# Two-layer transformer with differential attention, convolution, Fourier mixing and MLP

A Trainium2 kernel in Tile, and a series of changes to it. Each change is traced through the code, then its result is given.

The kernel runs two layers over 1024 image and 256 context tokens: input projections, four heads of differential attention, an output projection, an MLP and a closing normalisation. Most matmuls split each fp32 operand into float32r hi and lo parts, which `mm3` multiplies in three passes into PSUM tiles of tags `p3` and `p1`, two slots each. SBUF work tiles come from tag `s5` with 25 slots and `s4` with 20, while DRAM tiles carry Q, K, V and the mixer outputs `MT` between stages. Generators interleave side work: `mod_rest` advances between projection units, and attention runs a software pipeline in which `att_AV` and `att_fin` leave their second halves in `tails`. The framework derives waits from the order in which the code traces reads and writes.

## The inputs

The reference program's inputs, by name, type and shape:

~~~text
x: float32 [1, 1024, 1024]
c: float32 [1, 1024]
ctx: float32 [1, 256, 1024]
c_ctx: float32 [1024]
w_mod: float32 [2, 1024, 6144]
b_mod: float32 [2, 6144]
w_in: float32 [2, 1024, 2560]
diff_lambda: float32 [2, 4, 64]
subln_w: float32 [2, 128]
conv_w: float32 [2, 3, 256]
conv_b: float32 [2, 256]
w_out: float32 [2, 1024, 1024]
ln1_g: float32 [2, 1024]
ln1_b: float32 [2, 1024]
w_up: float32 [2, 1024, 4096]
w_down: float32 [2, 4096, 1024]
ln2_g: float32 [2, 1024]
ln2_b: float32 [2, 1024]
~~~

## The kernel

This version passes the check below. Parts that the changes do not touch are left out, as marked.

~~~python
import math
import numpy as np
import concourse.bacc as bacc
import concourse.bass as bass
import concourse.tile as tile
from concourse import mybir
from concourse.bass_utils import run_bass_kernel_spmd
F32 = mybir.dt.float32
F32R = mybir.dt.float32r
AF = mybir.ActivationFunctionType
ALU = mybir.AluOpType
AX = mybir.AxisListType
PSUM = bass.MemoryType.PSUM
DRAM = bass.MemoryType.DRAM
D = 1024
SEQ = 1024
CTX = 256
TOK = SEQ + CTX
DEPTH = 2
NH = 4
FF = 4096
KT = D // 128
NFF = FF // 128
ALPHA = (2 * DEPTH) ** 0.25
SCALE = 64 ** -0.5
LN_EPS = 1e-5
RMS_EPS = 1e-5
Q0, K0, U0, GB0, GC0, FB0 = 0, 4, 8, 10, 12, 14
REST = [(0, 2), (0, 3), (0, 4), (0, 5), (1, 0), (1, 1), (1, 2), (1, 3), (1, 4), (1, 5)]
NREST0 = 6
WQ = 2
BG = 4
SQ = 'scalar'
def host_layout(a):
    a = {k: np.asarray(v) for k, v in a.items()}
    xa = np.concatenate([a["x"][0], a["ctx"][0]], axis=0)
    o = {}
    o["xn"] = xa
    o["xT"] = xa.T.reshape(KT, 128, TOK)
    o["cT"] = np.stack([a["c"][0], a["c_ctx"]], 0).reshape(2, KT, 128).transpose(2, 1, 0)
    wm = a["w_mod"]
    o["wm01"] = wm[0][:, :2048].reshape(KT, 128, 2, KT, 128).transpose(3, 1, 0, 2, 4)
    o["wmr"] = np.stack([wm[l][:, c * D:(c + 1) * D].reshape(KT, 128, D).transpose(1, 0, 2)
                         for l, c in REST])
    o["bmc"] = a["b_mod"].reshape(2, 6, KT, 128).transpose(3, 0, 1, 2)
    o["bmr"] = a["b_mod"].reshape(2, 6, D)
    wi = a["w_in"]
    cols = [0, 128, 256, 384, 512, 640, 768, 896, 1536, 1664, 1792, 1920, 2048, 2176, 2304, 2432]
    o["wi"] = np.stack([np.stack([wi[l][:, c:c + 128].reshape(KT, 128, 128).transpose(1, 0, 2)
                                  for c in cols]) for l in range(2)])
    o["wv"] = wi[:, :, 1024:1536].reshape(2, KT, 128, 2, 256).transpose(0, 3, 2, 1, 4)
    o["wo"] = a["w_out"].reshape(2, KT, 128, D)
    o["wu"] = a["w_up"].reshape(2, KT, 128, NFF, 128).transpose(0, 3, 2, 1, 4)
    o["wd"] = a["w_down"].reshape(2, NFF, 128, D)
    cw = np.concatenate([a["conv_w"], a["conv_b"][:, None]], axis=1)
    o["cw"] = cw.reshape(2, 4, 2, 128).transpose(3, 0, 2, 1)
    ln = np.stack([a["ln1_g"], a["ln1_b"], a["ln2_g"], a["ln2_b"]], 1)
    o["lnr"] = ln
    o["lnc"] = ln.reshape(2, 4, KT, 128).transpose(3, 0, 1, 2)
    o["sub"] = a["subln_w"].T
    o["dl"] = a["diff_lambda"].reshape(1, 512)
    return {k: np.ascontiguousarray(v) for k, v in o.items()}
def const_arrays():
# ... lines 64 to 82 left out
    tc = (2 * np.arange(128)[None, :] + np.arange(2)[:, None]).reshape(-1)
    pc = 2 * np.pi * ((p[:, None] * tc[None]) % 256) / 256
    o["dc"] = np.concatenate([np.cos(ph) / 256, np.cos(pc) / 128], 1)
    o["ds"] = np.concatenate([np.sin(ph) / 256, np.sin(pc) / 128], 1)
    o["id"] = np.eye(128)
    o["f4"] = np.array([[1, 0], [0, 1], [1, 0], [0, 1]])
    return {k: np.ascontiguousarray(v.astype(np.float32)) for k, v in o.items()}
def chunks(n):
    out = []
    c = 0
    while c < n:
        out.append((c, min(512, n - c)))
        c += 512
    return out
class Prog:
    def __init__(self, nc, tc, a, out, pools):
        self.nc, self.tc, self.a, self.out = nc, tc, a, out
        self.cp, self.sp, self.pp, self.dp = pools
        self.n = 0
        self.wsrc, self.wrdy = [], []
        self.WQ = 2
        self.sq = getattr(nc, SQ)
        self.bg = []
    def nm(self, s):
        self.n += 1
        return f"{s}_{self.n}"
    def s5(self, dt=F32, shape=(128, 1280)):
        return self.sp.tile(list(shape), dt, tag="s5", bufs=self.N5, name=self.nm("a"))
    def s4(self, dt=F32, shape=(128, 1024)):
        return self.sp.tile(list(shape), dt, tag="s4", bufs=self.N4, name=self.nm("b"))
    def sm(self, shape, dt=F32, bufs=4, tag=None):
        tag = tag or "sm" + "x".join(map(str, shape))
        return self.cp.tile(list(shape), dt, tag=tag, bufs=bufs, name=self.nm("c"))
    def cst(self, shape, dt=F32):
        n = self.nm("k")
        return self.cp.tile(list(shape), dt, tag=n, bufs=1, name=n)
    def p3(self):
        t = self.pp.tile([128, 3, 512], F32, tag="p3", bufs=2, name=self.nm("p"))
        return t.rearrange("p a b -> p (a b)")
    def p1(self):
        return self.pp.tile([128, 512], F32, tag="p1", bufs=2, name=self.nm("q"))
    def dr(self, shape, dt=F32):
        n = self.nm("d")
        return self.dp.tile(list(shape), dt, tag=n, bufs=1, name=n)
    def load(self, dst, src):
        if dst.dtype == F32R:
            dst = dst.bitcast(F32)
        self.nc.sync.dma_start(dst, src)
    def store(self, dst, src):
        if src.dtype == F32R:
            src = src.bitcast(F32)
        self.sq.dma_start(dst, src)
    def lo(self, out, x, hi, eng=None):
        (eng or self.nc.vector).tensor_tensor(out, x, hi, op=ALU.subtract)
    def mm3(self, out, lh, ll, rh, rl, start, stop):
        mm = self.nc.tensor.matmul
        mm(out, lh, rh, start=start, stop=False)
        mm(out, lh, rl, start=False, stop=False)
        mm(out, ll, rh, start=False, stop=stop)
    def wq_push(self, src, shape, los=None):
        self.wsrc.append((src, shape, los))
    def wq_fill(self, depth):
        while self.wsrc and len(self.wrdy) < depth:
            src, shape, los = self.wsrc.pop(0)
            self.wrdy.append(self.wblock(src, shape, los=los))
    def wget(self):
        self.wq_fill(1)
        return self.wrdy.pop(0)
    def run_bg(self, n):
        while n > 0 and self.bg:
            try:
                n -= next(self.bg[0])
            except StopIteration:
                self.bg.pop(0)
    def flush_bg(self):
        while self.bg:
            self.run_bg(1)
    def setup(self):
        nc = self.nc
        self.ident = self.cst([128, 128])
        self.load(self.ident, self.a["id"])
        self.one = self.cst([128, 2])
        nc.vector.memset(self.one, 1.0)
        one = self.s4(F32, [128, 128])
        nc.vector.memset(one, 1.0)
        self.ones = self.cst([128, 128], F32R)
        nc.vector.tensor_copy(self.ones, one)
        self.mhalf = self.cst([128, 16])
        nc.vector.memset(self.mhalf, -0.5)
        self.cw = self.cst([128, 2, 2, 4])
        self.lnc = self.cst([128, 2, 4, KT])
        self.bmc = self.cst([128, 2, 6, KT])
        self.sub = self.cst([128, 2])
        for t, n in ((self.bmc, "bmc"), (self.cw, "cw"), (self.lnc, "lnc"), (self.sub, "sub")):
            self.load(t, self.a[n])
        self.modc = self.cst([128, 2, 6, 2, KT])
        c = self.cst([128, KT, 2])
        self.load(c, self.a["cT"])
        self.sT = self.cst([128, KT, 2])
        nc.scalar.activation(self.sT, c, AF.Exp, scale=-1.0)
        nc.vector.tensor_scalar(self.sT, self.sT, 1.0, None, op0=ALU.add)
        nc.vector.reciprocal(self.sT, self.sT)
        nc.vector.tensor_tensor(self.sT, self.sT, c, op=ALU.mult)
# ... lines 186 to 208 left out
    def mod_first(self, ct):
# ... lines 210 to 212 left out
        for kt in range(KT):
            for i in range(2):
                nc.tensor.matmul(ps[0:4, 0:256], self.sHL[:, kt], w[kt // 4][i][:, kt % 4],
                                 start=kt == 0 and i == 0, stop=kt == KT - 1 and i == 1)
        r = self.sm([4, 256], bufs=2)
        nc.scalar.copy(r, ps[0:4, 0:256])
        pt = self.p1()
        for i in range(2):
            nc.tensor.matmul(pt[:, 2 * i:2 * i + 2], r[:, 128 * i:128 * i + 128], self.fold4,
                             start=True, stop=True)
        for i in range(2):
            nc.vector.tensor_scalar(self.modc[:, 0, i, :, ct], pt[:, 2 * i:2 * i + 2],
                                    self.bmc[:, 0, i, ct:ct + 1], float(i), op0=ALU.add, op1=ALU.add)
    def mod_rest(self, idx):
        nc = self.nc
        l, ch = REST[idx]
        vecs = (0, 1) if (l == 0 or ch < 2) else (0,)
        acc = {v: self.s4() for v in vecs}
        vecs = vecs[::-1]
        for kt in range(KT):
            w = self.sp.tile([128, 1024], F32, tag="mw", bufs=2, name=self.nm("w"))
            self.load(w, self.a["wmr"][idx, :, kt])
            for v in vecs:
                s = self.sT[:, kt, v:v + 1]
                if kt == 0:
                    nc.gpsimd.tensor_scalar(acc[v], w, s, 0.0, op0=ALU.mult, op1=ALU.add)
                elif v == 1:
                    nc.vector.scalar_tensor_tensor(acc[v], w, s, acc[v], op0=ALU.mult, op1=ALU.add)
                else:
                    nc.scalar.mul(w, w, s)
                    nc.gpsimd.tensor_tensor(acc[v], w, acc[v], op=ALU.add)
            yield 1
        for v in vecs:
            hi = self.s4(F32R)
            lo = self.s4(F32R)
            nc.scalar.copy(hi, acc[v])
            self.lo(lo, acc[v], hi)
            yield 1
            if ch in (2, 5):
                row = self.s4(F32, [1, 1024])
                br = self.s4(F32, [1, 1024])
                self.load(br, self.a["bmr"][l, ch:ch + 1])
                for n in range(2):
                    ps = self.p1()
                    sl = slice(512 * n, 512 * n + 512)
                    nc.tensor.matmul(ps, self.ones, hi[:, sl], start=True, stop=False)
                    nc.tensor.matmul(ps, self.ones, lo[:, sl], start=False, stop=True)
                    nc.vector.tensor_tensor(row[:, sl], ps[0:1], br[:, sl], op=ALU.add)
                g = self.dr([1, 1024])
                self.store(g, row)
                self.grow[(l, ch, v)] = g
            else:
                ps = self.p1()
                for ct in range(KT):
                    sl = slice(128 * ct, 128 * ct + 128)
                    o = ps[:, 2 * ct:2 * ct + 2]
                    nc.tensor.matmul(o, hi[:, sl], self.ones[:, 0:2], start=True, stop=False)
                    nc.tensor.matmul(o, lo[:, sl], self.ones[:, 0:2], start=False, stop=True)
                pv = ps[:, 0:16].rearrange("p (k two) -> p k two", two=2)[:, :, 0]
                if ch in (1, 4):
                    nc.vector.scalar_tensor_tensor(self.modc[:, l, ch, v], pv, 1.0, self.bmc[:, l, ch],
                                                   op0=ALU.add, op1=ALU.add)
                else:
                    nc.vector.tensor_tensor(self.modc[:, l, ch, v], pv, self.bmc[:, l, ch], op=ALU.add)
            yield 0
    def fold(self, l, which, lc, ch, vecs):
        nc = self.nc
        A = self.cst([128, 2, KT])
        B = self.cst([128, 2, KT])
        for v in vecs:
            nc.vector.tensor_tensor(A[:, v], self.lnc[:, lc, which], self.modc[:, l, ch + 1, v], op=ALU.mult)
            nc.vector.tensor_tensor(B[:, v], self.lnc[:, lc, which + 1], self.modc[:, l, ch + 1, v], op=ALU.mult)
            nc.vector.tensor_tensor(B[:, v], B[:, v], self.modc[:, l, ch, v], op=ALU.add)
        return A, B
    def first_xmod(self):
        nc = self.nc
        X = []
# ... lines 290 to 292 left out
        def part(kt):
            for b in range(2):
                for c, w in chunks(TOK):
                    self.mm3(ps[b][:, c:c + w], W[b][0][:, kt], W[b][1][:, kt], X[kt][0][:, c:c + w],
                             X[kt][1][:, c:c + w], kt == 0, kt == KT - 1)
        for kt in range(KT):
# ... lines 299 to 305 left out
            lo = self.s5(F32R)
            nc.scalar.copy(hi, x)
            self.lo(lo, x, hi, nc.gpsimd)
            X.append((hi, lo))
            if kt == 1:
                W = [self.wget(), self.wget()]
# ... lines 312 to 314 left out
        part(KT - 1)
        return X, ps
    def wblock(self, src, shape, eng=None, los=None):
        raw = self.s4(F32, shape)
        self.load(raw, src)
        hi = self.s4(F32R, shape)
        lo = (los or self.s4)(F32R, shape)
        self.nc.scalar.copy(hi, raw)
        self.lo(lo, raw, hi, eng)
        return hi, lo
    def proj(self, X, n, bg=0):
        wh, wl = self.wget()
        self.wq_fill(self.WQ)
        ps = self.p3()
        for c, w in chunks(n):
            if bg:
                self.run_bg(1)
            for kt in range(KT):
                xh, xl = X[kt]
                self.mm3(ps[:, c:c + w], wh[:, kt], wl[:, kt], xh[:, c:c + w], xl[:, c:c + w],
                         kt == 0, kt == KT - 1)
        return ps
    def qk(self, ps, n, h, key):
        nc = self.nc
        x = self.s5()
        if key == "q":
            nc.scalar.mul(x[:, :n], ps[:, :n], SCALE)
        else:
            nc.scalar.copy(x[:, :n], ps[:, :n])
        sh = self.s4()
        nc.vector.stream_shuffle(sh, x[:, :SEQ], [i ^ 16 for i in range(32)])
        nc.gpsimd.tensor_tensor(x[:, :SEQ], x[:, :SEQ], self.rc, op=ALU.mult)
        nc.vector.tensor_tensor(sh, sh, self.rs, op=ALU.mult)
        nc.vector.tensor_tensor(x[:, :SEQ], x[:, :SEQ], sh, op=ALU.add)
        hi = self.s5(F32R)
        lo = self.s5(F32R)
        nc.scalar.copy(hi[:, :n], x[:, :n])
        self.lo(lo[:, :n], x[:, :n], hi[:, :n])
        dh = self.dr([128, TOK])
        dl = self.dr([128, TOK])
        self.store(dh[:, :n], hi[:, :n])
        self.store(dl[:, :n], lo[:, :n])
        self.qkd[(key, h)] = (dh, dl)
    def vproj(self, X, l, pair):
        nc = self.nc
        w = [self.wget(), self.wget()]
        self.wq_fill(self.WQ)
        for t in range(TOK // 128):
            ps = self.p1()
            sl = slice(128 * t, 128 * t + 128)
            for kt in range(KT):
                xh, xl = X[kt]
                wh, wl = w[kt // 4]
                self.mm3(ps[:, :256], xh[:, sl], xl[:, sl], wh[:, kt % 4], wl[:, kt % 4],
                         kt == 0, kt == KT - 1)
            if t % 2 == 0:
                v = self.s4(F32R, [128, 2, 2, 256])
            nc.scalar.copy(v[:, 0, t % 2], ps[:, :256])
            self.lo(v[:, 1, t % 2], ps[:, :256], v[:, 0, t % 2])
            if t % 2:
                for i in range(2):
                    self.store(self.Vd[pair][i][:, t - 1:t + 1], v[:, i])
            yield
    def mt_store(self, kt, hi, lo, n):
        g, i = self.MTG[kt]
        self.store(self.MT[g][0][i, :, :n], hi[:, :n])
        self.store(self.MT[g][1][i, :, :n], lo[:, :n])
    def mix_out(self, x, kt, n):
        hi = self.s5(F32R)
        lo = self.s5(F32R)
        self.nc.scalar.copy(hi[:, :n], x[:, :n])
        self.lo(lo[:, :n], x[:, :n], hi[:, :n])
        self.mt_store(kt, hi, lo, n)
    def conv_u(self, X, n):
        z = self.s5()
        ps = self.proj(X, n)
        self.nc.scalar.copy(z[:, :n], ps[:, :n])
        return z
    def conv_gc(self, X, l, b, n, z):
        nc = self.nc
        ps = self.proj(X, n)
        nc.vector.tensor_tensor(z[:, :n], ps[:, :n], z[:, :n], op=ALU.mult)
        y = self.s5()
        c = self.cw[:, l, b]
        nc.vector.tensor_scalar(y[:, :n], z[:, :n], c[:, 1:2], c[:, 3:4], op0=ALU.mult, op1=ALU.add)
        for s, e in ((0, SEQ), (SEQ, n)):
            if e > s:
                nc.vector.scalar_tensor_tensor(y[:, s + 1:e], z[:, s:e - 1], c[:, 0:1], y[:, s + 1:e],
                                               op0=ALU.mult, op1=ALU.add)
                nc.vector.scalar_tensor_tensor(y[:, s:e - 1], z[:, s + 1:e], c[:, 2:3], y[:, s:e - 1],
                                               op0=ALU.mult, op1=ALU.add)
        return y
    def conv_gb(self, X, b, n, y):
        ps = self.proj(X, n)
        self.nc.vector.tensor_tensor(y[:, :n], ps[:, :n], y[:, :n], op=ALU.mult)
        self.mix_out(y, 4 + b, n)
    def fourier1(self, PS, n):
# ... lines 412 to 414 left out
        for b in range(2):
# ... lines 416 to 420 left out
            R = self.s5(F32, [128, 10, 128])
# ... lines 422 to 445 left out
    def fourier2(self, n):
# ... lines 447 to 467 left out
        for b in range(2):
            hi, lo = comps[b]
            po = self.p3()
            for r0 in range(0, nr, 2):
# ... lines 472 to 480 left out
                for i in range(2):
                    sl = slice(128 * (r0 + i), 128 * (r0 + i) + 128)
                    for j in range(2):
                        c = slice(256 * i + 128 * j, 256 * i + 128 * j + 128)
                        self.mm3(po[:, sl], pm[:, 0, c], pm[:, 1, c], cs[j][0][:, sl], cs[j][1][:, sl],
                                 j == 0, j == 1)
            h, lw = self.s5(F32R), self.s5(F32R)
            for s, e, nn in ((0, SEQ, 8), (SEQ, n, 2)):
                if e > s:
                    pv = po[:, s:e].rearrange("p (r s) -> p r s", r=nn)
                    hv = h[:, s:e].rearrange("p (s r) -> p r s", r=nn)
                    lv = lw[:, s:e].rearrange("p (s r) -> p r s", r=nn)
                    nc.scalar.copy(hv, pv)
                    self.lo(lv, pv, hv)
            self.mt_store(6 + b, h, lw, n)
    def in_proj(self, X, l, PS=None):
        n = TOK if l == 0 else SEQ
        self.WQ = WQ
        self.qkd = {}
        self.Vd = [[self.dr([128, 10, 256]) for _ in range(2)] for _ in range(2)]
        self.MTG = {4: (0, 0), 5: (0, 1), 6: (0, 2), 7: (0, 3), 0: (1, 0), 1: (1, 1), 2: (1, 2), 3: (2, 0)}
        self.MT = [[self.dr([c, 128, TOK]) for _ in range(2)] for c in (4, 3, 1)]
        wi = self.a["wi"][l]
        self.bg = [self.mod_rest(i) for i in (range(NREST0) if l == 0 else range(NREST0, len(REST)))]
        units = ["f0", "f1", "k0", "q0", "v0", "u0", "c0", "g0", "k1", "q1", "u1", "c1", "g1",
                 "k2", "q2", "k3", "q3", "v1"]
        base = {"f": FB0, "k": K0, "q": Q0, "u": U0, "c": GC0, "g": GB0}
        if PS is not None:
            units = units[2:]
        for u in units:
            b = int(u[1])
            if u[0] == "v":
                for i in range(2):
                    self.wq_push(self.a["wv"][l, b, :, 4 * i:4 * i + 4], [128, 4, 256])
            else:
                self.wq_push(wi[base[u[0]] + b], [128, KT, 128])
        self.wq_fill(2)
        if PS is None:
            PS = []
        else:
            self.fourier1(PS, n)
        st = {}
        for u in units:
            b = int(u[1])
            if u[0] == "f":
                PS.append(self.proj(X, n))
                if b:
                    self.fourier1(PS, n)
            elif u[0] in "kq":
                if u == "k0":
                    self.rc = self.s4()
                    self.load(self.rc, self.a["rc"])
                    self.rs = self.s4()
                    self.load(self.rs, self.a["rs"])
                m = TOK if u[0] == "k" else n
                self.qk(self.proj(X, m), m, b, u[0])
            elif u == "v0":
                for _ in self.vproj(X, l, 0):
                    pass
                self.fourier2(n)
            elif u[0] == "u":
                st["z"] = self.conv_u(X, n)
            elif u[0] == "c":
                st["y"] = self.conv_gc(X, l, b, n, st["z"])
            elif u[0] == "g":
                self.conv_gb(X, b, n, st["y"])
            self.run_bg(BG if u != "v0" else 2 * BG)
        self.flush_bg()
        self.v1 = self.vproj(X, l, 1)
    def v_load(self, h):
        V = []
        for i in range(2):
            v = self.s5(F32R, [128, 10, 128])
            self.load(v, self.Vd[h // 2][i][:, :, 128 * (h % 2):128 * (h % 2) + 128])
            V.append(v)
        return V
    def head_load(self, h, l):
        n = TOK if l == 0 else SEQ
        qh, ql = self.qkd[("q", h)]
        kh, kl = self.qkd[("k", h)]
        Q, K = [], []
        for p in range(2):
            r = slice(64 * p, 64 * p + 64)
            q = self.s5(F32R)
            self.load(q[0:64, :n], qh[r, :n])
            self.load(q[64:128, :n], ql[r, :n])
            k = self.s5(F32R), self.s5(F32R)
            for i in range(2):
                self.load(k[0][64 * i:64 * i + 64], kh[r])
                self.load(k[1][64 * i:64 * i + 64], kl[r])
            Q.append(q)
            K.append(k)
        return Q, K
    def att_S(self, l, h, qb, keys, p, E, S, sums):
        nc = self.nc
        Q, K = self.heads[h]
# ... lines 577 to 589 left out
        nc.scalar.activation(e[:, :nkey], ps[:, :nkey], AF.Exp, bias=mx, accum_out=s)
        E.append(e)
        S.append(s)
    def att_mix(self, l, nkey, E, S):
        nc = self.nc
        cf = self.sm([128, 1], bufs=16)
        nc.vector.reciprocal(cf, S[1])
        nc.vector.scalar_tensor_tensor(cf, cf, self.nlam[:, l:l + 1], S[0], op0=ALU.mult, op1=ALU.mult)
        nc.gpsimd.tensor_scalar(E[1][:, :nkey], E[1][:, :nkey], cf, 0.0, op0=ALU.mult, op1=ALU.add)
        nc.gpsimd.tensor_tensor(E[0][:, :nkey], E[1][:, :nkey], E[0][:, :nkey], op=ALU.add)
    def att_T(self, nk, E, aT, b):
        nc = self.nc
        for g in range((nk + 3) // 4):
            w = min(4, nk - 4 * g)
            pt = self.p1().rearrange("p (a q) -> p a q", q=128)
            for i in range(w):
                c = 128 * (4 * g + i)
                nc.tensor.transpose(pt[:, i], E[0][:, c:c + 128], self.ident)
            ah, al = aT[g]
            bs = slice(128 * b, 128 * b + 128)
            nc.scalar.copy(ah[:, :w, bs], pt[:, :w])
            self.lo(al[:, :w, bs], pt[:, :w], ah[:, :w, bs])
    def att_AV(self, l, h, qb, keys, aT, oT, sums, m):
        nc = self.nc
        V = self.vh[h]
        nk = len(keys)
        po = self.p1()[:, :256]
        for i, kt in enumerate(keys):
            ah, al = aT[i // 4]
            self.mm3(po, V[0][:, kt], V[1][:, kt], ah[:, i % 4], al[:, i % 4], i == 0, i == nk - 1)
        o = oT[:, 128 * qb:128 * qb + 256]
        nc.scalar.copy(o, po)
        sq = self.s4(F32, [128, 256])
        nc.scalar.activation(sq, po, AF.Square)
        ms = m[:, qb:qb + 2]
        nc.vector.scalar_tensor_tensor(ms, sums[:, qb:qb + 2], RMS_EPS, sums[:, qb:qb + 2],
                                       op0=ALU.mult, op1=ALU.mult)
        yield
        ps = self.p1()
        for t in range(2):
            c = slice(128 * t, 128 * t + 128)
            nc.tensor.matmul(ps[:, 2 * t:2 * t + 2], sq[:, c], self.one, start=True, stop=True)
        pv = ps[:, 0:4].rearrange("p (t two) -> p t two", two=2)[:, :, 0]
        nc.vector.scalar_tensor_tensor(ms, pv, 1.0 / 128, ms, op0=ALU.mult, op1=ALU.add)
        if h == NH - 1:
            nc.gpsimd.tensor_tensor(ms, ms, self.mhalf[:, 0:2], op=ALU.pow)
    def att_fin(self, l, h, oT, m):
        nc = self.nc
        n = TOK if l == 0 else SEQ
        nb = n // 128
        nc.gpsimd.tensor_tensor(m[:, :nb], m[:, :nb], self.mhalf[:, :nb], op=ALU.pow)
        yield
        pt = self.p1()
        nc.tensor.transpose(pt[0:nb, 0:128], m[:, :nb], self.ident)
        mr = self.sm([10, 128], bufs=2)
        nc.vector.tensor_copy(mr[0:nb], pt[0:nb, 0:128])
        dm = self.dr([10, 128])
        self.store(dm[0:nb], mr[0:nb])
        mb = self.s5()
        self.load(mb[:, :n], dm.rearrange("a b -> (a b)")[None, :n].to_broadcast([128, n]))
        nc.vector.scalar_tensor_tensor(oT[:, :n], oT[:, :n], self.sub[:, l:l + 1], mb[:, :n],
                                       op0=ALU.mult, op1=ALU.mult)
        self.mix_out(oT, h, n)
    def att_last(self, l, oT, m):
        nc = self.nc
        n = TOK if l == 0 else SEQ
        hi, lo = self.last
        for c, w in chunks(n):
            pt = self.p1()
            for i in range(w // 128):
                t = c // 128 + i
# ... lines 661 to 668 left out
    def attention(self, l):
# ... lines 670 to 677 left out
        st = {}
        tails = []
        for kt in range(KT):
            self.wq_push(self.a["wo"][l, kt], [128, D], self.s5)
        self.heads = {0: self.head_load(0, l)}
        self.vh = {}
        def run_tails():
            for f in list(tails):
                try:
                    next(f)
                except StopIteration:
                    tails.remove(f)
        def v1(k):
            for _ in range(k):
                try:
                    next(self.v1)
                except StopIteration:
                    pass
        N = len(jobs)
        for i in range(N + 3):
            if i < N:
                h, qb, keys, b, first, last = jobs[i]
                if first:
                    st["h", h] = (self.s5(), self.sm([128, 10], bufs=3, tag="sums"),
                                  self.sm([128, 10], bufs=3, tag="mrow"))
                st[i] = E, S = [], []
                self.att_S(l, h, qb + b, keys, 0, E, S, st["h", h][1])
            if i < 2:
                v1(5)
                if i == 1:
                    v1(1)
                    self.vh[0] = self.v_load(0)
            if 0 < i <= N:
                self.att_mix(l, 128 * len(jobs[i - 1][2]), *st[i - 1])
            if i < N:
                self.att_S(l, h, qb + b, keys, 1, E, S, st["h", h][1])
                if qb == 2 and b == 1 and h + 1 < NH:
                    self.heads[h + 1] = self.head_load(h + 1, l)
                    self.vh[h + 1] = self.v_load(h + 1)
                if h == NH - 1 and qb == 4:
                    self.wq_fill(4 if b == 0 else 8)
            run_tails()
            k = i - 2
            if 0 <= k < N:
                h, qb, keys, b, first, last = jobs[k]
                nk = len(keys)
                if b == 0:
                    st["aT", h, qb] = [(self.s4(F32R, [128, 4, 256]), self.s4(F32R, [128, 4, 256]))
                                       for _ in range((nk + 3) // 4)]
                self.att_T(nk, st.pop(k)[0], st["aT", h, qb], b)
            k = i - 3
            if 0 <= k < N:
                h, qb, keys, b, first, last = jobs[k]
                if b == 1:
                    tails.append(self.att_AV(l, h, qb, keys, st.pop(("aT", h, qb)), *st["h", h]))
                    next(tails[-1])
                if h and qb == 0 and b == 1:
                    tails.append(self.att_fin(l, h - 1, st["h", h - 1][0], st["h", h - 1][2]))
                    next(tails[-1])
        self.wq_fill(8)
        self.tails = tails
        oT, _, m = st["h", NH - 1]
        self.last = self.s5(F32R), self.s5(F32R)
        self.fin = self.att_last(l, oT, m)
    def layernorm(self, y):
        nc = self.nc
        st = self.sm([128, 2, 6], bufs=3)
        for i in range(2):
            nc.vector.bn_stats(st[:, i], y[:, 512 * i:512 * i + 512])
        mv = self.sm([128, 2], bufs=4, tag="mv")
        nc.vector.bn_aggr(mv, st)
        r = self.sm([128, 1], bufs=16)
        nc.vector.tensor_scalar(r, mv[:, 1:2], LN_EPS, None, op0=ALU.add)
        nc.gpsimd.tensor_tensor(r, r, self.mhalf[:, 0:1], op=ALU.pow)
        nc.vector.tensor_scalar(y, y, mv[:, 0:1], r, op0=ALU.subtract, op1=ALU.mult)
    def bcast(self, ap):
        t = self.s4()
        self.load(t, ap.to_broadcast([128, D]))
        return t
# ... lines 757 to 783 left out
    def out_proj(self, l):
        nc = self.nc
        n = TOK if l == 0 else SEQ
        T = n // 128
        W = [self.wget() for kt in range(KT)]
        A, B = self.fold(l, 0, l, 3, (0, 1) if l == 0 else (0,))
# ... lines 790 to 796 left out
        def step(k=1):
            for _ in range(k):
                if work:
                    try:
                        next(work[0])
                    except StopIteration:
                        work.pop(0)
                        step()
        def mload(t):
            sl = slice(128 * t, 128 * t + 128)
            ld[t] = (self.s4(F32R, [128, KT, 128]), self.s4(F32R, [128, KT, 128]), self.p3())
            for g, k0, k1 in ((0, 4, 8), (1, 0, 3)):
                for i in range(2):
                    self.load(ld[t][i][:, k0:k1], self.MT[g][i][:, :, sl].rearrange("k p t -> p k t"))
        order = (4, 5, 6, 7, 0, 1, 2, 3)
        def mms(t, c, part=3):
            mh, ml, ps = ld[t]
            sl = slice(128 * t, 128 * t + 128)
            for i, kt in enumerate(order):
                if (i < 7 and part & 1) or (i == 7 and part & 2):
                    lh, ll = (mh[:, kt], ml[:, kt]) if i < 7 else (self.last[0][:, sl], self.last[1][:, sl])
                    self.mm3(ps[:, c:c + 512], lh, ll, W[kt][0][:, c:c + 512],
                             W[kt][1][:, c:c + 512], i == 0, i == KT - 1)
# ... lines 820 to 864 left out
    def up(self, X2, l, f, n):
        nc = self.nc
        ps = self.proj(X2, n)
        r = self.s5()
        nc.scalar.activation(r[:, :n], ps[:, :n], AF.Relu)
        hi, lo = self.s5(F32R), self.s5(F32R)
        nc.scalar.activation(hi[:, :n], r[:, :n], AF.Square)
        nc.gpsimd.tensor_tensor(r[:, :n], r[:, :n], r[:, :n], op=ALU.mult)
        self.lo(lo[:, :n], r[:, :n], hi[:, :n])
        return hi, lo
    def down(self, l, j, H, n, post=None, W=None, step=None):
        nc = self.nc
        if W is None:
            W = {0: [self.wget() for i in range(2)]}
            W[1] = W[0]
        self.wq_fill(2)
        for t in range(n // 128):
# ... lines 882 to 884 left out
            for c in (0, 512):
                ps = self.p1()
                for i in range(2):
                    hh, hl = H[i]
                    wh, wl = W[int(t >= 8)][i]
                    self.mm3(ps, hh[:, sl], hl[:, sl], wh[:, c:c + 512], wl[:, c:c + 512], i == 0, i == 1)
                a = self.acc[t][:, c:c + 512]
                if j == 0:
                    nc.scalar.copy(a, ps)
                else:
                    nc.vector.tensor_tensor(a, ps, a, op=ALU.add)
                if step:
                    step()
            if post:
                post(t)
    def mlp(self, X2, l):
        nc = self.nc
        n = TOK if l == 0 else SEQ
        self.acc = []
        self.WQ = 2
        H = {}
        seq = [("u", 0), ("u", 1), ("u", 2)]
        J = NFF // 2
        for j in range(J):
            seq.append(("d", j))
            seq += [("u", f) for f in (2 * j + 3, 2 * j + 4) if f < NFF]
        for k, i in seq:
            if k == "u":
                self.wq_push(self.a["wu"][l, i], [128, KT, 128])
            elif i < J - 1:
                for e in range(2):
                    self.wq_push(self.a["wd"][l, 2 * i + e], [128, D])
        self.wq_fill(2)
        self.gs = {}
        def fold_res(t):
            v = int(t >= 8)
            if v not in self.gs:
                self.gs[v] = self.bcast(self.grow[(l, 5, v)])
            xr = self.s4()
            self.load(xr, self.X2d[t])
            y = self.acc[t]
            nc.gpsimd.tensor_tensor(y, y, self.gs[v], op=ALU.mult)
            nc.vector.scalar_tensor_tensor(y, xr, ALPHA, y, op0=ALU.mult, op1=ALU.add)
        for k, i in seq:
            if k == "u":
                H[i] = self.up(X2, l, i, n)
            elif i < J - 1:
                self.down(l, i, (H.pop(2 * i), H.pop(2 * i + 1)), n, post=fold_res if i == J - 2 else None)
        self.lastH = (H.pop(NFF - 2), H.pop(NFF - 1))
    def finish(self, l):
        nc = self.nc
        n = TOK if l == 0 else SEQ
        T = n // 128
        last = l == DEPTH - 1
        W = {}
        for v in range(2 if n > SEQ else 1):
            W[v] = []
            for i in range(2):
                raw = self.s4()
                self.load(raw, self.a["wd"][l, NFF - 2 + i])
                nc.gpsimd.tensor_tensor(raw, raw, self.gs[v], op=ALU.mult)
                al = self.s5 if v else self.s4
                hi, lo = al(F32R, [128, D]), al(F32R, [128, D])
                nc.scalar.copy(hi, raw)
                self.lo(lo, raw, hi)
                W[v].append((hi, lo))
        lg = self.bcast(self.a["lnr"][l, 2:3])
        lb = self.bcast(self.a["lnr"][l, 3:4])
        X = []
        if not last:
            A, B = self.fold(l + 1, 2, l, 0, (0, 1))
# ... lines 956 to 958 left out
        def step(k=1):
            for _ in range(k):
                if work:
                    try:
                        next(work[0])
                    except StopIteration:
                        work.pop(0)
                        step()
        def resid(t, eng):
            y = ys[t]
            v = int(t >= 8)
            if last or v == 0:
# ... lines 971 to 975 left out
                else:
                    d = self.dr([128, D])
                    self.store(d, xr)
                    xres[t] = d
        def pair(t):
            if not X:
                X.extend((self.s5(F32R), self.s5(F32R)) for _ in range(KT))
            yield from self.to_T([ys[t], ys[t + 1]], A, B, int(t >= 8), X, 128 * t)
            for i in range(2):
                resid(t + i, nc.gpsimd)
                ys.pop(t + i)
            yield
        def post(t):
            y = self.acc[t]
            self.layernorm(y)
            ys[t] = y
            if last:
                resid(t, nc.vector if t == T - 1 else nc.gpsimd)
            elif t % 2:
                work.append(pair(t - 1))
        self.down(l, NFF // 2 - 1, self.lastH, n, post=post, W=W, step=step)
        while work:
            step()
        self.xres = xres
        return X
def build(nc, a, out, upto=99):
    Prog.N5, Prog.N4 = 25, 20
    with tile.TileContext(nc, schedule_with_timeline_sim=True) as tc:
        with tc.tile_pool(name="cp", bufs=1) as cp, tc.tile_pool(name="sp", bufs=1) as sp, \
             tc.tile_pool(name="pp", bufs=1, space=PSUM) as pp, \
             tc.tile_pool(name="dp", bufs=1, space=DRAM) as dp:
            P = Prog(nc, tc, a, out, (cp, sp, pp, dp))
            P.setup()
            P.lam()
            P.xres = {t: a["xn"][128 * t:128 * t + 128] for t in range(10)}
            X, PS = P.first_xmod()
            step = 0
            for l in range(DEPTH):
                for f in (lambda: P.in_proj(X, l, PS if l == 0 else None), lambda: P.attention(l), lambda: P.out_proj(l),
                          lambda: P.mlp(X2, l), lambda: P.finish(l)):
                    if step >= upto:
                        return P
                    r = f()
                    if step % 5 == 2:
                        X2 = r
                    if step % 5 == 4:
                        X = r
                    step += 1
    return P
def kernel(**inputs):
    arr = host_layout(inputs)
    arr.update(const_arrays())
    nc = bacc.Bacc("TRN2", target_bir_lowering=False, num_devices=1, dynamic_dma_scratch_size=1024)
    a = {k: nc.dram_tensor(k, list(v.shape), F32, kind="ExternalInput").ap() for k, v in arr.items()}
    out = nc.dram_tensor("out", [SEQ, D], F32, kind="ExternalOutput").ap()
    build(nc, a, out)
    r = run_bass_kernel_spmd(nc, [arr], core_ids=[0])
    return np.asarray(r.results[0]["out"]).reshape(1, SEQ, D)
~~~

## The check

Each version is built for the chip and then run in the instruction-level simulator with its race detector on. The run must end, and the outputs must be finite and agree with the reference within bounds. A version can fail by a data race (a PSUM bank conflict among them), a semaphore race, a deadlock, NaN or inf, wrong values, a read of memory that it has not written, or a refusal by the build. The simulator fills memory that was never written with NaN and refuses most reads of bytes that still belong to an earlier tile. Tile gives a tile its slot at its first write; tiles of one tag take their slots in the order in which the code first writes them, while other ready work may be reordered; a deadlock over slots is found when the kernel is built.

## Change 1, to the kernel above

~~~diff
--- before.py
+++ after.py
@@ -30,6 +30,8 @@
 NREST0 = 6
 WQ = 2
 BG = 4
+SLICES = (2, 4, 7)
+LAG = 2
 SQ = 'scalar'
 def host_layout(a):
     a = {k: np.asarray(v) for k, v in a.items()}
@@ -368,12 +370,12 @@
                 self.mm3(ps[:, :256], xh[:, sl], xl[:, sl], wh[:, kt % 4], wl[:, kt % 4],
                          kt == 0, kt == KT - 1)
             if t % 2 == 0:
-                v = self.s4(F32R, [128, 2, 2, 256])
-            nc.scalar.copy(v[:, 0, t % 2], ps[:, :256])
-            self.lo(v[:, 1, t % 2], ps[:, :256], v[:, 0, t % 2])
+                v = self.s4(F32, [128, 2, 256])
             if t % 2:
-                for i in range(2):
-                    self.store(self.Vd[pair][i][:, t - 1:t + 1], v[:, i])
+                nc.vector.tensor_copy(v[:, 1], ps[:, :256])
+                self.store(self.Vd[pair][:, t - 1:t + 1], v)
+            else:
+                nc.scalar.copy(v[:, 0], ps[:, :256])
             yield
     def mt_store(self, kt, hi, lo, n):
         g, i = self.MTG[kt]
@@ -497,7 +499,7 @@
         n = TOK if l == 0 else SEQ
         self.WQ = WQ
         self.qkd = {}
-        self.Vd = [[self.dr([128, 10, 256]) for _ in range(2)] for _ in range(2)]
+        self.Vd = [self.dr([128, 10, 256]) for _ in range(2)]
         self.MTG = {4: (0, 0), 5: (0, 1), 6: (0, 2), 7: (0, 3), 0: (1, 0), 1: (1, 1), 2: (1, 2), 3: (2, 0)}
         self.MT = [[self.dr([c, 128, TOK]) for _ in range(2)] for c in (4, 3, 1)]
         wi = self.a["wi"][l]
@@ -548,12 +550,9 @@
         self.flush_bg()
         self.v1 = self.vproj(X, l, 1)
     def v_load(self, h):
-        V = []
-        for i in range(2):
-            v = self.s5(F32R, [128, 10, 128])
-            self.load(v, self.Vd[h // 2][i][:, :, 128 * (h % 2):128 * (h % 2) + 128])
-            V.append(v)
-        return V
+        v = self.s5(F32, [128, 10, 128])
+        self.load(v, self.Vd[h // 2][:, :, 128 * (h % 2):128 * (h % 2) + 128])
+        return v
     def head_load(self, h, l):
         n = TOK if l == 0 else SEQ
         qh, ql = self.qkd[("q", h)]
@@ -605,18 +604,21 @@
             for i in range(w):
                 c = 128 * (4 * g + i)
                 nc.tensor.transpose(pt[:, i], E[0][:, c:c + 128], self.ident)
-            ah, al = aT[g]
             bs = slice(128 * b, 128 * b + 128)
-            nc.scalar.copy(ah[:, :w, bs], pt[:, :w])
-            self.lo(al[:, :w, bs], pt[:, :w], ah[:, :w, bs])
+            if g == 1:
+                nc.vector.tensor_copy(aT[g][:, :w, bs], pt[:, :w])
+            else:
+                nc.scalar.copy(aT[g][:, :w, bs], pt[:, :w])
+            yield
     def att_AV(self, l, h, qb, keys, aT, oT, sums, m):
         nc = self.nc
         V = self.vh[h]
         nk = len(keys)
         po = self.p1()[:, :256]
         for i, kt in enumerate(keys):
-            ah, al = aT[i // 4]
-            self.mm3(po, V[0][:, kt], V[1][:, kt], ah[:, i % 4], al[:, i % 4], i == 0, i == nk - 1)
+            nc.tensor.matmul(po, V[:, kt], aT[i // 4][:, i % 4], start=i == 0, stop=i == nk - 1)
+            if i in SLICES and i < nk - 1:
+                yield
         o = oT[:, 128 * qb:128 * qb + 256]
         nc.scalar.copy(o, po)
         sq = self.s4(F32, [128, 256])
@@ -694,7 +696,15 @@
                 except StopIteration:
                     pass
         N = len(jobs)
-        for i in range(N + 3):
+        none = iter(())
+        avq = []
+        def av():
+            if avq:
+                try:
+                    next(avq[0])
+                except StopIteration:
+                    avq.pop(0)
+        for i in range(N + LAG + 1):
             if i < N:
                 h, qb, keys, b, first, last = jobs[i]
                 if first:
@@ -707,6 +717,7 @@
                 if i == 1:
                     v1(1)
                     self.vh[0] = self.v_load(0)
+            av()
             if 0 < i <= N:
                 self.att_mix(l, 128 * len(jobs[i - 1][2]), *st[i - 1])
             if i < N:
@@ -716,24 +727,30 @@
                     self.vh[h + 1] = self.v_load(h + 1)
                 if h == NH - 1 and qb == 4:
                     self.wq_fill(4 if b == 0 else 8)
-            run_tails()
-            k = i - 2
+            k = i - LAG
+            T = none
             if 0 <= k < N:
                 h, qb, keys, b, first, last = jobs[k]
                 nk = len(keys)
                 if b == 0:
-                    st["aT", h, qb] = [(self.s4(F32R, [128, 4, 256]), self.s4(F32R, [128, 4, 256]))
-                                       for _ in range((nk + 3) // 4)]
-                self.att_T(nk, st.pop(k)[0], st["aT", h, qb], b)
-            k = i - 3
-            if 0 <= k < N:
-                h, qb, keys, b, first, last = jobs[k]
-                if b == 1:
-                    tails.append(self.att_AV(l, h, qb, keys, st.pop(("aT", h, qb)), *st["h", h]))
-                    next(tails[-1])
-                if h and qb == 0 and b == 1:
-                    tails.append(self.att_fin(l, h - 1, st["h", h - 1][0], st["h", h - 1][2]))
-                    next(tails[-1])
+                    st["aT", h, qb] = [self.s4(F32, [128, 4, 256]) for _ in range((nk + 3) // 4)]
+                T = self.att_T(nk, st.pop(k)[0], st["aT", h, qb], b)
+            next(T, None)
+            av()
+            for _ in T:
+                pass
+            run_tails()
+            if 0 <= k < N and b == 1:
+                def whole(l=l, h=h, qb=qb, keys=keys, fin=(h and qb == 0)):
+                    g = self.att_AV(l, h, qb, keys, st.pop(("aT", h, qb)), *st["h", h])
+                    yield from g
+                    if fin:
+                        f = self.att_fin(l, h - 1, st["h", h - 1][0], st["h", h - 1][2])
+                        next(f)
+                        tails.append(f)
+                avq.append(whole())
+        while avq:
+            av()
         self.wq_fill(8)
         self.tails = tails
         oT, _, m = st["h", NH - 1]
~~~

The change keeps V and aT as single F32 tiles instead of hi/lo pairs, and spreads att_AV over iterations through avq and av(). Two things are to be checked: whether the aT tiles held by pending whole() generators fit the s4 slots beside those wq_fill(8) takes, and whether att_fin reads m only after every att_AV of that head has written its columns.

With ten key tiles `att_AV` yields three times inside its loop and once after `ms`, so a `whole()` takes five `next` calls to retire. `av()` runs four times per pair of jobs. In layer 1 the first of sixteen pairs is queued in iteration 3; iterations 4 to 32 make 58 calls, so iteration 33 opens with the fourth step of the twelfth pair. That step ends its matmuls, freeing its own `aT`, and first writes `sq`. Head 3's four pairs hold 4 x 3 = 12 `aT` tiles, and `wq_fill(8)` holds eight `wo` hi tiles: all 20 slots.

`sq` waits. The `ps` matmul needs `sq`; the thirteenth pair's `po` follows `ps` in `p1`'s order, so no `aT` is released. `mms` reads the `wo` tiles beside `mload`'s later `s4` tiles. The circle is closed.

`avq` is first in, first out, so `att_fin` finds `m` complete. Head 2's `att_fin` stops at its `yield` in the final drain, a second fault, but slots are settled in the build, before any run.

Verdict: it deadlocks.

Result: the version deadlocked.

~~~text
DeadlockException: Deadlock detected!
Tile b_2774_16507 (needed by I-16508, InstActivation from kernel.py::625) is waiting for a slot of tag 's4' of pool 'sp' (bufs=20); all of that tag's slots are held by b_2265_14438, b_2268_14444, b_2669_16137, b_2670_16138, b_2671_16139, b_2703_16260, b_2706_16266, b_2708_16270, b_2709_16271, b_2710_16272, b_2725_16327, b_2728_16333, b_2731_16339, b_2734_16345, b_2747_16398, b_2748_16399, b_2749_16400, b_2768_16482, b_2769_16483, b_2770_16484.
If the tiles on a line above must be live at the same time, raise bufs= for their tag or give some of them another tag.
  line 1048, in kernel: build(nc, a, out)
  line 1020, in build: with tile.TileContext(nc, schedule_with_timeline_sim=True) as tc:
~~~

## Change 2, to the kernel above

This one passes the check and is taken as given; a later change starts from it.

~~~diff
--- before.py
+++ after.py
@@ -131,7 +131,7 @@
     def store(self, dst, src):
         if src.dtype == F32R:
             src = src.bitcast(F32)
-        self.sq.dma_start(dst, src)
+        self.nc.sync.dma_start(dst, src)
     def lo(self, out, x, hi, eng=None):
         (eng or self.nc.vector).tensor_tensor(out, x, hi, op=ALU.subtract)
     def mm3(self, out, lh, ll, rh, rl, start, stop):
@@ -149,11 +149,12 @@
         self.wq_fill(1)
         return self.wrdy.pop(0)
     def run_bg(self, n):
-        while n > 0 and self.bg:
-            try:
-                n -= next(self.bg[0])
-            except StopIteration:
-                self.bg.pop(0)
+        for _ in range(n):
+            if self.bg:
+                try:
+                    next(self.bg[0])
+                except StopIteration:
+                    self.bg.pop(0)
     def flush_bg(self):
         while self.bg:
             self.run_bg(1)
~~~

## Change 3, on top of change 2

This one passes the check and is taken as given; some later changes start from it.

~~~diff
--- before.py
+++ after.py
@@ -28,9 +28,7 @@
 Q0, K0, U0, GB0, GC0, FB0 = 0, 4, 8, 10, 12, 14
 REST = [(0, 2), (0, 3), (0, 4), (0, 5), (1, 0), (1, 1), (1, 2), (1, 3), (1, 4), (1, 5)]
 NREST0 = 6
-WQ = 2
-BG = 4
-SQ = 'scalar'
+HP = 400
 def host_layout(a):
     a = {k: np.asarray(v) for k, v in a.items()}
     xa = np.concatenate([a["x"][0], a["ctx"][0]], axis=0)
@@ -100,8 +98,6 @@
         self.cp, self.sp, self.pp, self.dp = pools
         self.n = 0
         self.wsrc, self.wrdy = [], []
-        self.WQ = 2
-        self.sq = getattr(nc, SQ)
         self.bg = []
     def nm(self, s):
         self.n += 1
@@ -162,9 +158,7 @@
         nc = self.nc
         self.ident = self.cst([128, 128])
         self.load(self.ident, self.a["id"])
-        self.one = self.cst([128, 2])
-        nc.vector.memset(self.one, 1.0)
-        one = self.s4(F32, [128, 128])
+        one = self.cst([128, 128])
         nc.vector.memset(one, 1.0)
         self.ones = self.cst([128, 128], F32R)
         nc.vector.tensor_copy(self.ones, one)
@@ -231,7 +225,7 @@
         acc = {v: self.s4() for v in vecs}
         vecs = vecs[::-1]
         for kt in range(KT):
-            w = self.sp.tile([128, 1024], F32, tag="mw", bufs=2, name=self.nm("w"))
+            w = self.s4()
             self.load(w, self.a["wmr"][idx, :, kt])
             for v in vecs:
                 s = self.sT[:, kt, v:v + 1]
@@ -275,7 +269,7 @@
                                                    op0=ALU.add, op1=ALU.add)
                 else:
                     nc.vector.tensor_tensor(self.modc[:, l, ch, v], pv, self.bmc[:, l, ch], op=ALU.add)
-            yield 0
+            yield
     def fold(self, l, which, lc, ch, vecs):
         nc = self.nc
         A = self.cst([128, 2, KT])
@@ -323,13 +317,11 @@
         self.nc.scalar.copy(hi, raw)
         self.lo(lo, raw, hi, eng)
         return hi, lo
-    def proj(self, X, n, bg=0):
+    def proj(self, X, n):
         wh, wl = self.wget()
-        self.wq_fill(self.WQ)
+        self.wq_fill(2)
         ps = self.p3()
         for c, w in chunks(n):
-            if bg:
-                self.run_bg(1)
             for kt in range(KT):
                 xh, xl = X[kt]
                 self.mm3(ps[:, c:c + w], wh[:, kt], wl[:, kt], xh[:, c:c + w], xl[:, c:c + w],
@@ -359,7 +351,7 @@
     def vproj(self, X, l, pair):
         nc = self.nc
         w = [self.wget(), self.wget()]
-        self.wq_fill(self.WQ)
+        self.wq_fill(2)
         for t in range(TOK // 128):
             ps = self.p1()
             sl = slice(128 * t, 128 * t + 128)
@@ -496,7 +488,6 @@
             self.mt_store(6 + b, h, lw, n)
     def in_proj(self, X, l, PS=None):
         n = TOK if l == 0 else SEQ
-        self.WQ = WQ
         self.qkd = {}
         self.Vd = [[self.dr([128, 10, 256]) for _ in range(2)] for _ in range(2)]
         self.MTG = {4: (0, 0), 5: (0, 1), 6: (0, 2), 7: (0, 3), 0: (1, 0), 1: (1, 1), 2: (1, 2), 3: (2, 0)}
@@ -545,7 +536,7 @@
                 st["y"] = self.conv_gc(X, l, b, n, st["z"])
             elif u[0] == "g":
                 self.conv_gb(X, b, n, st["y"])
-            self.run_bg(BG if u != "v0" else 2 * BG)
+            self.run_bg(5 if l == 0 else 3)
         self.flush_bg()
         self.v1 = self.vproj(X, l, 1)
     def v_load(self, h):
@@ -621,7 +612,10 @@
         o = oT[:, 128 * qb:128 * qb + 256]
         nc.scalar.copy(o, po)
         sq = self.s4(F32, [128, 256])
-        nc.scalar.activation(sq, po, AF.Square)
+        nc.gpsimd.tensor_tensor(sq, o, o, op=ALU.mult)
+        sh = self.s4(F32R, [128, 2, 256])
+        nc.gpsimd.tensor_scalar(sh[:, 0], sq, 1.0, 0.0, op0=ALU.mult, op1=ALU.add)
+        self.lo(sh[:, 1], sq, sh[:, 0], nc.gpsimd)
         ms = m[:, qb:qb + 2]
         nc.vector.scalar_tensor_tensor(ms, sums[:, qb:qb + 2], RMS_EPS, sums[:, qb:qb + 2],
                                        op0=ALU.mult, op1=ALU.mult)
@@ -629,17 +623,15 @@
         ps = self.p1()
         for t in range(2):
             c = slice(128 * t, 128 * t + 128)
-            nc.tensor.matmul(ps[:, 2 * t:2 * t + 2], sq[:, c], self.one, start=True, stop=True)
+            for i in range(2):
+                nc.tensor.matmul(ps[:, 2 * t:2 * t + 2], sh[:, i, c], self.ones[:, 0:2], start=i == 0, stop=i == 1)
         pv = ps[:, 0:4].rearrange("p (t two) -> p t two", two=2)[:, :, 0]
         nc.vector.scalar_tensor_tensor(ms, pv, 1.0 / 128, ms, op0=ALU.mult, op1=ALU.add)
-        if h == NH - 1:
-            nc.gpsimd.tensor_tensor(ms, ms, self.mhalf[:, 0:2], op=ALU.pow)
+        nc.gpsimd.tensor_tensor(ms, ms, self.mhalf[:, 0:2], op=ALU.pow)
     def att_fin(self, l, h, oT, m):
         nc = self.nc
         n = TOK if l == 0 else SEQ
         nb = n // 128
-        nc.gpsimd.tensor_tensor(m[:, :nb], m[:, :nb], self.mhalf[:, :nb], op=ALU.pow)
-        yield
         pt = self.p1()
         nc.tensor.transpose(pt[0:nb, 0:128], m[:, :nb], self.ident)
         mr = self.sm([10, 128], bufs=2)
@@ -733,8 +725,7 @@
                     tails.append(self.att_AV(l, h, qb, keys, st.pop(("aT", h, qb)), *st["h", h]))
                     next(tails[-1])
                 if h and qb == 0 and b == 1:
-                    tails.append(self.att_fin(l, h - 1, st["h", h - 1][0], st["h", h - 1][2]))
-                    next(tails[-1])
+                    self.att_fin(l, h - 1, st["h", h - 1][0], st["h", h - 1][2])
         self.wq_fill(8)
         self.tails = tails
         oT, _, m = st["h", NH - 1]
@@ -902,7 +893,6 @@
         nc = self.nc
         n = TOK if l == 0 else SEQ
         self.acc = []
-        self.WQ = 2
         H = {}
         seq = [("u", 0), ("u", 1), ("u", 2)]
         J = NFF // 2
@@ -944,8 +934,7 @@
                 raw = self.s4()
                 self.load(raw, self.a["wd"][l, NFF - 2 + i])
                 nc.gpsimd.tensor_tensor(raw, raw, self.gs[v], op=ALU.mult)
-                al = self.s5 if v else self.s4
-                hi, lo = al(F32R, [128, D]), al(F32R, [128, D])
+                hi, lo = self.s4(F32R), self.s4(F32R)
                 nc.scalar.copy(hi, raw)
                 self.lo(lo, raw, hi)
                 W[v].append((hi, lo))
@@ -1000,7 +989,7 @@
         self.xres = xres
         return X
 def build(nc, a, out, upto=99):
-    Prog.N5, Prog.N4 = 25, 20
+    Prog.N5, Prog.N4 = 25, 21
     with tile.TileContext(nc, schedule_with_timeline_sim=True) as tc:
         with tc.tile_pool(name="cp", bufs=1) as cp, tc.tile_pool(name="sp", bufs=1) as sp, \
              tc.tile_pool(name="pp", bufs=1, space=PSUM) as pp, \
~~~

## Change 4, on top of change 3

~~~diff
--- before.py
+++ after.py
@@ -234,15 +234,15 @@
                 elif v == 1:
                     nc.vector.scalar_tensor_tensor(acc[v], w, s, acc[v], op0=ALU.mult, op1=ALU.add)
                 else:
-                    nc.scalar.mul(w, w, s)
+                    nc.gpsimd.tensor_scalar(w, w, s, 0.0, op0=ALU.mult, op1=ALU.add)
                     nc.gpsimd.tensor_tensor(acc[v], w, acc[v], op=ALU.add)
-            yield 1
+            yield
         for v in vecs:
             hi = self.s4(F32R)
             lo = self.s4(F32R)
             nc.scalar.copy(hi, acc[v])
             self.lo(lo, acc[v], hi)
-            yield 1
+            yield
             if ch in (2, 5):
                 row = self.s4(F32, [1, 1024])
                 br = self.s4(F32, [1, 1024])
@@ -632,6 +632,8 @@
         nc = self.nc
         n = TOK if l == 0 else SEQ
         nb = n // 128
+        nc.gpsimd.tensor_tensor(m[:, :nb], m[:, :nb], self.mhalf[:, :nb], op=ALU.pow)
+        yield
         pt = self.p1()
         nc.tensor.transpose(pt[0:nb, 0:128], m[:, :nb], self.ident)
         mr = self.sm([10, 128], bufs=2)
@@ -725,7 +727,8 @@
                     tails.append(self.att_AV(l, h, qb, keys, st.pop(("aT", h, qb)), *st["h", h]))
                     next(tails[-1])
                 if h and qb == 0 and b == 1:
-                    self.att_fin(l, h - 1, st["h", h - 1][0], st["h", h - 1][2])
+                    tails.append(self.att_fin(l, h - 1, st["h", h - 1][0], st["h", h - 1][2]))
+                    next(tails[-1])
         self.wq_fill(8)
         self.tails = tails
         oT, _, m = st["h", NH - 1]
~~~

The change moves the scaling of w in mod_rest to gpsimd, replaces `yield 1` by a bare `yield`, and makes att_fin a generator that applies pow to m before its transpose. Two things are to be checked: whether run_bg accepts a yielded None, and whether each column of m is raised to -0.5 exactly once between att_AV and the transpose.

`run_bg` in the version it starts from is `for _ in range(n)` around a bare `next(self.bg[0])`. The yielded value is discarded and only `StopIteration` pops a generator, so None serves as well as 1, also under `flush_bg`. The gpsimd scaling of `w` follows the `v == 1` read, because `vecs` is reversed, and precedes the addition into `acc[v]`.

`att_AV` closes with `nc.gpsimd.tensor_tensor(ms, ms, self.mhalf[:, 0:2], op=ALU.pow)`, with no condition on the head. When `att_fin` is started for head `h - 1`, `run_tails` has resumed every pair of that head, so each column of `m` already holds x^-0.5. The added line in `att_fin` raises `m[:, :nb]` to -0.5 again: (x^-0.5)^-0.5 = x^0.25.

The second half transposes that into `mr`, and `mb` multiplies `oT` by the fourth root of the mean square where its inverse square root belongs. Heads 0, 1 and 2 pass through `att_fin` in both layers, so three of the eight rows entering `out_proj` are finite but wrong.

Verdict: it gives wrong values.

Result: the version gave wrong values.

~~~text
output 0 (1, 1024, 1024): relative error 1.348e+00 (under 2e-2 is asked for); farthest at (0, 858, 161): 6.399555683135986 for -4.593380451202393
~~~

## Change 5, to the kernel above

~~~diff
--- before.py
+++ after.py
@@ -30,6 +30,8 @@
 NREST0 = 6
 WQ = 2
 BG = 4
+SLICES = (2, 4, 7)
+LAG = 2
 SQ = 'scalar'
 def host_layout(a):
     a = {k: np.asarray(v) for k, v in a.items()}
@@ -368,12 +370,12 @@
                 self.mm3(ps[:, :256], xh[:, sl], xl[:, sl], wh[:, kt % 4], wl[:, kt % 4],
                          kt == 0, kt == KT - 1)
             if t % 2 == 0:
-                v = self.s4(F32R, [128, 2, 2, 256])
-            nc.scalar.copy(v[:, 0, t % 2], ps[:, :256])
-            self.lo(v[:, 1, t % 2], ps[:, :256], v[:, 0, t % 2])
+                v = self.s4(F32, [128, 2, 256])
             if t % 2:
-                for i in range(2):
-                    self.store(self.Vd[pair][i][:, t - 1:t + 1], v[:, i])
+                nc.vector.tensor_copy(v[:, 1], ps[:, :256])
+                self.store(self.Vd[pair][:, t - 1:t + 1], v)
+            else:
+                nc.scalar.copy(v[:, 0], ps[:, :256])
             yield
     def mt_store(self, kt, hi, lo, n):
         g, i = self.MTG[kt]
@@ -497,7 +499,7 @@
         n = TOK if l == 0 else SEQ
         self.WQ = WQ
         self.qkd = {}
-        self.Vd = [[self.dr([128, 10, 256]) for _ in range(2)] for _ in range(2)]
+        self.Vd = [self.dr([128, 10, 256]) for _ in range(2)]
         self.MTG = {4: (0, 0), 5: (0, 1), 6: (0, 2), 7: (0, 3), 0: (1, 0), 1: (1, 1), 2: (1, 2), 3: (2, 0)}
         self.MT = [[self.dr([c, 128, TOK]) for _ in range(2)] for c in (4, 3, 1)]
         wi = self.a["wi"][l]
@@ -548,12 +550,9 @@
         self.flush_bg()
         self.v1 = self.vproj(X, l, 1)
     def v_load(self, h):
-        V = []
-        for i in range(2):
-            v = self.s5(F32R, [128, 10, 128])
-            self.load(v, self.Vd[h // 2][i][:, :, 128 * (h % 2):128 * (h % 2) + 128])
-            V.append(v)
-        return V
+        v = self.s5(F32, [128, 10, 128])
+        self.load(v, self.Vd[h // 2][:, :, 128 * (h % 2):128 * (h % 2) + 128])
+        return v
     def head_load(self, h, l):
         n = TOK if l == 0 else SEQ
         qh, ql = self.qkd[("q", h)]
@@ -605,18 +604,21 @@
             for i in range(w):
                 c = 128 * (4 * g + i)
                 nc.tensor.transpose(pt[:, i], E[0][:, c:c + 128], self.ident)
-            ah, al = aT[g]
             bs = slice(128 * b, 128 * b + 128)
-            nc.scalar.copy(ah[:, :w, bs], pt[:, :w])
-            self.lo(al[:, :w, bs], pt[:, :w], ah[:, :w, bs])
+            if g == 1:
+                nc.vector.tensor_copy(aT[g][:, :w, bs], pt[:, :w])
+            else:
+                nc.scalar.copy(aT[g][:, :w, bs], pt[:, :w])
+            yield
     def att_AV(self, l, h, qb, keys, aT, oT, sums, m):
         nc = self.nc
         V = self.vh[h]
         nk = len(keys)
         po = self.p1()[:, :256]
         for i, kt in enumerate(keys):
-            ah, al = aT[i // 4]
-            self.mm3(po, V[0][:, kt], V[1][:, kt], ah[:, i % 4], al[:, i % 4], i == 0, i == nk - 1)
+            nc.tensor.matmul(po, V[:, kt], aT[i // 4][:, i % 4], start=i == 0, stop=i == nk - 1)
+            if i in SLICES and i < nk - 1:
+                yield
         o = oT[:, 128 * qb:128 * qb + 256]
         nc.scalar.copy(o, po)
         sq = self.s4(F32, [128, 256])
@@ -624,7 +626,7 @@
         ms = m[:, qb:qb + 2]
         nc.vector.scalar_tensor_tensor(ms, sums[:, qb:qb + 2], RMS_EPS, sums[:, qb:qb + 2],
                                        op0=ALU.mult, op1=ALU.mult)
-        yield
+        yield True
         ps = self.p1()
         for t in range(2):
             c = slice(128 * t, 128 * t + 128)
@@ -694,7 +696,13 @@
                 except StopIteration:
                     pass
         N = len(jobs)
-        for i in range(N + 3):
+        none = iter(())
+        avq = []
+        def av():
+            if avq:
+                if next(avq[0]):
+                    tails.append(avq.pop(0))
+        for i in range(N + LAG + 1):
             if i < N:
                 h, qb, keys, b, first, last = jobs[i]
                 if first:
@@ -707,6 +715,7 @@
                 if i == 1:
                     v1(1)
                     self.vh[0] = self.v_load(0)
+            av()
             if 0 < i <= N:
                 self.att_mix(l, 128 * len(jobs[i - 1][2]), *st[i - 1])
             if i < N:
@@ -715,25 +724,31 @@
                     self.heads[h + 1] = self.head_load(h + 1, l)
                     self.vh[h + 1] = self.v_load(h + 1)
                 if h == NH - 1 and qb == 4:
-                    self.wq_fill(4 if b == 0 else 8)
-            run_tails()
-            k = i - 2
+                    self.wq_fill(2 + 2 * b)
+            k = i - LAG
+            T = none
             if 0 <= k < N:
                 h, qb, keys, b, first, last = jobs[k]
                 nk = len(keys)
                 if b == 0:
-                    st["aT", h, qb] = [(self.s4(F32R, [128, 4, 256]), self.s4(F32R, [128, 4, 256]))
-                                       for _ in range((nk + 3) // 4)]
-                self.att_T(nk, st.pop(k)[0], st["aT", h, qb], b)
-            k = i - 3
-            if 0 <= k < N:
-                h, qb, keys, b, first, last = jobs[k]
-                if b == 1:
-                    tails.append(self.att_AV(l, h, qb, keys, st.pop(("aT", h, qb)), *st["h", h]))
-                    next(tails[-1])
-                if h and qb == 0 and b == 1:
-                    tails.append(self.att_fin(l, h - 1, st["h", h - 1][0], st["h", h - 1][2]))
-                    next(tails[-1])
+                    st["aT", h, qb] = [self.s4(F32, [128, 4, 256]) for _ in range((nk + 3) // 4)]
+                T = self.att_T(nk, st.pop(k)[0], st["aT", h, qb], b)
+            next(T, None)
+            av()
+            for _ in T:
+                pass
+            run_tails()
+            if 0 <= k < N and b == 1:
+                def whole(l=l, h=h, qb=qb, keys=keys, fin=(h and qb == 0)):
+                    g = self.att_AV(l, h, qb, keys, st.pop(("aT", h, qb)), *st["h", h])
+                    yield from g
+                    if fin:
+                        f = self.att_fin(l, h - 1, st["h", h - 1][0], st["h", h - 1][2])
+                        next(f)
+                        tails.append(f)
+                avq.append(whole())
+        while avq:
+            av()
         self.wq_fill(8)
         self.tails = tails
         oT, _, m = st["h", NH - 1]
~~~

The change uses single F32 tiles for V and aT, slices att_AV through avq, moves a whole() to tails at `yield True`, and fills fewer weight blocks during the last head. Two things are to be checked: whether p1's two slots suffice while po stays open across the yields, and whether att_fin reads m only after all tails of that head have written it.

Tag `p1` has two slots. A `whole()` over ten key tiles opens `po` in its first step and reads it for the last time in its fourth, the one ending in `yield True`. `av()` runs four times in the two iterations between queueings, so one `po` is open at a time. Beside it, `pt` in `att_T`, `ps` in the tail and `pt` in `att_fin` are each filled and copied out before the next is written, sharing the second slot. Each tile fills a bank, and the Trainium skill (PSUM — Partial Sum Buffer) confines the clearing by a start flag to that bank, so `po` keeps its sum.

Inside the loop, on True the generator moves to `tails`, and `run_tails` of the same iteration issues its last write of `ms`. The `whole()` of head `h`, `qb == 0`, is queued after all of head `h - 1` and starts `att_fin` only after its own `yield from g`. `next(f)` raises a complete `m` once, `att_AV` raising only `h == NH - 1`. The following `run_tails` transposes it, inside the loop for head 2 too.

Verdict: it passes the check.

Result: the version passed the check.

## Change 6, on top of change 3

~~~diff
--- before.py
+++ after.py
@@ -234,15 +234,15 @@
                 elif v == 1:
                     nc.vector.scalar_tensor_tensor(acc[v], w, s, acc[v], op0=ALU.mult, op1=ALU.add)
                 else:
-                    nc.scalar.mul(w, w, s)
+                    nc.gpsimd.tensor_scalar(w, w, s, 0.0, op0=ALU.mult, op1=ALU.add)
                     nc.gpsimd.tensor_tensor(acc[v], w, acc[v], op=ALU.add)
-            yield 1
+            yield
         for v in vecs:
             hi = self.s4(F32R)
             lo = self.s4(F32R)
             nc.scalar.copy(hi, acc[v])
             self.lo(lo, acc[v], hi)
-            yield 1
+            yield
             if ch in (2, 5):
                 row = self.s4(F32, [1, 1024])
                 br = self.s4(F32, [1, 1024])
~~~

The change scales w in mod_rest with a gpsimd tensor_scalar instead of nc.scalar.mul, and replaces `yield 1` by a bare `yield`. Two things are to be checked: whether run_bg and flush_bg advance the generators correctly when next() returns None, and whether the in-place scaling of w comes after the v == 1 read of w and before the addition into acc[v].

`run_bg` in the version it starts from calls `next(self.bg[0])` inside `for _ in range(n)` and ignores the value; only `StopIteration` pops. A two-vector generator takes 13 resumptions, so layer 0 needs 6 x 13 = 78 and its sixteen units offer 16 x 5 = 80. Layer 1 needs 4 x 11 = 44 against 18 x 3 = 54. `flush_bg` repeats `run_bg(1)` until the list is empty, so a bare `yield` changes no count.

`vecs = vecs[::-1]` makes the order 1, 0. For `kt > 0` the vector engine first reads `w` for `v == 1`; the in-place gpsimd `tensor_scalar` is traced next and waits for that read as a write after a read. `nc.gpsimd.tensor_tensor(acc[v], w, acc[v], op=ALU.add)` then depends on the scaled `w`. At `kt == 0` neither vector alters `w`.

`w * s + 0.0` is the product that the scalar engine formed. `w`, `s` and `acc[v]` all lie in SBUF, and the `kt == 0` branch already issues this form on gpsimd.

Verdict: it passes the check.

Result: the version passed the check.

## Change 7, to the kernel above

~~~diff
--- before.py
+++ after.py
@@ -637,8 +637,6 @@
         nc = self.nc
         n = TOK if l == 0 else SEQ
         nb = n // 128
-        nc.gpsimd.tensor_tensor(m[:, :nb], m[:, :nb], self.mhalf[:, :nb], op=ALU.pow)
-        yield
         pt = self.p1()
         nc.tensor.transpose(pt[0:nb, 0:128], m[:, :nb], self.ident)
         mr = self.sm([10, 128], bufs=2)
@@ -732,8 +730,7 @@
                     tails.append(self.att_AV(l, h, qb, keys, st.pop(("aT", h, qb)), *st["h", h]))
                     next(tails[-1])
                 if h and qb == 0 and b == 1:
-                    tails.append(self.att_fin(l, h - 1, st["h", h - 1][0], st["h", h - 1][2]))
-                    next(tails[-1])
+                    self.att_fin(l, h - 1, st["h", h - 1][0], st["h", h - 1][2])
         self.wq_fill(8)
         self.tails = tails
         oT, _, m = st["h", NH - 1]
~~~

The change removes the pow on m and the yield from att_fin, and calls it directly instead of appending it to tails. Two things are to be checked: whether the tails of head h - 1 have written all of m when att_fin transposes it, and whether m has been raised to -0.5 exactly once for every head before it scales oT.

`att_fin` for head `h - 1` is called when `k = i - 3` is the second job of head `h`, `qb == 0`. Head `h - 1`'s last pair had its first `next` two iterations before, and `run_tails` in the next iteration ran it to its end. Every column of `m` is therefore written when the transpose is traced, and without a `yield` the direct call runs the whole body.

The power is raised in two places of the kernel above. `att_AV` applies it under `if h == NH - 1:`, that is for head 3 alone. For heads 0, 1 and 2 the only one was `nc.gpsimd.tensor_tensor(m[:, :nb], m[:, :nb], self.mhalf[:, :nb], op=ALU.pow)` in `att_fin`, which the diff deletes. Their `m` stays `pv` / 128 plus the epsilon term, raised zero times.

`mr`, `dm` and `mb` carry that mean square unchanged, and the last `scalar_tensor_tensor` multiplies `oT` by it where its inverse square root belongs. Three of four heads are finite but wrongly scaled in both layers, and `out_proj` mixes them into every output.

Verdict: it gives wrong values.

Result: the version gave wrong values.

~~~text
output 0 (1, 1024, 1024): relative error 1.375e+00 (under 2e-2 is asked for); farthest at (0, 858, 161): 7.186382293701172 for -4.593380451202393
~~~
